# A change to a kernel

A Trainium2 kernel in raw Bass. Each change is traced through the code before it is run; then its result is given, and at the end why.

## The inputs

From the reference program:

~~~python
D_MODEL = 1024
BATCH = 1
SEQ = 1024
DEPTH = 2
DEC_BATCH = 1
DEC_SEQ = 32
PAST_LEN = 1024
CHUNK = 64
N_MEM = 256
NORM_EPS = 1e-6
NEG_INF = -1e30
N_EVEN = (DEPTH + 1) // 2
N_ODD = DEPTH // 2
GLA_HEADS = 4
GLA_DK = 64
GLA_DV = 128
GLA_QK = GLA_HEADS * GLA_DK
GLA_V = GLA_HEADS * GLA_DV
GLA_LR = 16
GLA_TAU = 16.0
SWA_HEADS = 8
SWA_KV_HEADS = 2
SWA_GROUP = SWA_HEADS // SWA_KV_HEADS
SWA_HD = 64
WINDOW = 128
WIN_CHUNKS = WINDOW // CHUNK
N_BUCKETS = 32
MAX_DIST = 128
AB_SIZES = (GLA_QK, GLA_QK, GLA_V, GLA_V, GLA_LR, SWA_HEADS * SWA_HD, SWA_KV_HEADS * SWA_HD, SWA_KV_HEADS * SWA_HD)
AB_SPLIT = tuple(int(s) for s in np.cumsum(AB_SIZES)[:-1])
AB_IN = int(sum(AB_SIZES))
AB_OUT = GLA_V + SWA_HEADS * SWA_HD
RW_HD = 64
RW_HEADS = D_MODEL // RW_HD
RW_DECAY_LORA = 64
RW_A_LORA = 64
RW_G_LORA = 128
RW_LN_EPS = 64e-5
X_HEADS = 4
X_HD = D_MODEL // X_HEADS
D_FF = ((8 * D_MODEL + 3 * 256 - 1) // (3 * 256)) * 256
f32 = jnp.float32
~~~

The reference program's inputs, by name, type and shape:

~~~text
x_prompt: float32 [1, 1024, 1024]
x_sample: float32 [1, 32, 1024]
cache_swa_k: float32 [1, 1, 128, 2, 64]
cache_swa_v: float32 [1, 1, 128, 2, 64]
state_gla: float32 [1, 1, 4, 64, 128]
state_rwkv: float32 [1, 1, 16, 64, 64]
state_shift: float32 [1, 1, 1024]
cache_mem_k: float32 [2, 1, 256, 4, 256]
cache_mem_v: float32 [2, 1, 256, 4, 256]
mem_prompt: float32 [1, 256, 1024]
rel_bias: float32 [32, 8]
norm_mix: float32 [2, 1024]
norm_xattn: float32 [2, 1024]
norm_ffn: float32 [2, 1024]
norm_mem: float32 [2, 1024]
norm_final: float32 [1024]
ab_w_in: float32 [1, 1024, 2320]
gla_w_a2: float32 [1, 16, 256]
gla_b_a: float32 [1, 256]
gla_onorm: float32 [1, 128]
swa_sink: float32 [1, 8]
ab_w_out: float32 [1, 1024, 1024]
rw_mu: float32 [1, 6, 1024]
rw_wr: float32 [1, 1024, 1024]
rw_wk: float32 [1, 1024, 1024]
rw_wv: float32 [1, 1024, 1024]
rw_wo: float32 [1, 1024, 1024]
rw_w0: float32 [1, 1024]
rw_w1: float32 [1, 1024, 64]
rw_w2: float32 [1, 64, 1024]
rw_a0: float32 [1, 1024]
rw_a1: float32 [1, 1024, 64]
rw_a2: float32 [1, 64, 1024]
rw_g1: float32 [1, 1024, 128]
rw_g2: float32 [1, 128, 1024]
rw_kk: float32 [1, 1024]
rw_ka: float32 [1, 1024]
rw_rk: float32 [1, 16, 64]
rw_lnx_w: float32 [1, 1024]
rw_lnx_b: float32 [1, 1024]
xa_wq: float32 [2, 1024, 1024]
xa_wk: float32 [2, 1024, 1024]
xa_wv: float32 [2, 1024, 1024]
xa_wo: float32 [2, 1024, 1024]
ffn_w1: float32 [2, 1024, 2816]
ffn_w3: float32 [2, 1024, 2816]
ffn_w2: float32 [2, 2816, 1024]
~~~

## The kernel

This version passes the check below. Parts that the changes do not touch are left out, as marked.

~~~python
from contextlib import ExitStack, contextmanager
import numpy as np
import concourse.bass as bass
from concourse import mybir
F32 = mybir.dt.float32
F32R = mybir.dt.float32r
ALU = mybir.AluOpType
ACT = mybir.ActivationFunctionType
AX = mybir.AxisListType
ds = bass.ds
P = 128
D = 1024
KT = D // P
SEQ = 1024
DEC = 32
TOK = SEQ + DEC
BLOCKS = 3
BLK = TOK // BLOCKS
C = 32
NCH = TOK // C
NPC = SEQ // C
# ... lines 22 to 25 left out
SWA_HEADS, SWA_KV, WINDOW, CHUNK = 8, 2, 128, 64
N_BUCKETS = 32
KEYS = WINDOW + CHUNK
NEG = -1e30
RH = 16
PAIRS = RH // 2
# ... lines 32 to 36 left out
EXT = WINDOW + SEQ + WINDOW + CHUNK
EXT_CACHE = WINDOW + SEQ
EXT_NEW = EXT_CACHE + WINDOW
SWA_CHUNKS = SEQ // CHUNK + 1
# ... lines 41 to 46 left out
def semaphore(nc, name):
# ... lines 48 to 60 left out
def split(nc, name, src, hi, lo, kt=KT):
    with semaphore(nc, f"{name}_highs") as highs, semaphore(nc, f"{name}_lows") as lows, nc.Block() as block:
# ... lines 63 to 74 left out
def gla_scan(nc, ps, tag, first, n, q, k, v, mask_d, dec, y, state_in, state_out, ident):
    nm, pairs, NH = f"gla{tag}", GLA_HEADS // 2, GLA_HEADS
    with ExitStack() as ctx:
        sb = lambda s, *shape: ctx.enter_context(nc.sbuf_tensor(f"{nm}_{s}", [P, *shape], F32))
        sem = lambda s: ctx.enter_context(semaphore(nc, f"{nm}_{s}"))
# ... lines 80 to 82 left out
        g, kt, vt = sb("g", 2, P), sb("kt", 2, pairs, P), sb("vt", 2, P)
        cleared, mask_in, init_in = sem("cleared"), sem("mask_in"), sem("init_in")
        kv_padded, q_padded, made = sem("kv_padded"), sem("q_padded"), sem("made")
        turned, g_out, kt_out, vt_out = sem("turned"), sem("g_out"), sem("kt_out"), sem("vt_out")
# ... lines 87 to 90 left out
        def _(sp):
            sp.dma_start(mask[:], mask_d).then_inc(mask_in, 16)
            if state_in is not None:
# ... lines 94 to 102 left out
        def _(pool):
# ... lines 104 to 106 left out
            def pad(c, i, s):
                at = ds(c * C + first * C, C)
                def heads(dst, src, done):
                    for h in range(2):
                        cols = dst[:, s].rearrange("r p (a t) -> r (p a) t", t=C)[:, h:h + 7:6, :]
                        nc.gpsimd.tensor_copy(cols, src[:, h, :, at]).then_inc(done, 1)
                pool.wait_ge(made, c + 1)
                heads(kp, k, kv_padded)
                nc.gpsimd.tensor_copy(vst[:, s], v[:, :, at]).then_inc(kv_padded, 1)
# ... lines 116 to 119 left out
        def _(pe):
            pe.sem_inc(used, 2)
            pe.sem_inc(made, 2)
            def make(c, i, s):
# ... lines 124 to 128 left out
                nc.tensor.transpose(ps[:, 2, 0:P], vst[:, s].rearrange("p h t -> p (h t)"), ident[:])\
                    .then_inc(turned, 1)
# ... lines 131 to 136 left out
            def scan(c, i, s):
# ... lines 138 to 141 left out
                for p in range(pairs):
                    mm = nc.tensor.matmul(ps[:, 4, p * P:(p + 1) * P], kt[:, s, p, :], vt[:, s, :], start=True,
# ... lines 144 to 148 left out
                nc.tensor.matmul(ps[:, 5, 0:P], vt[:, s, :], g[:, s, :], start=False, stop=True).then_inc(y_done, 1)
# ... lines 150 to 153 left out
        def _(dve):
            dve.sem_inc(g_out, 1)
            dve.wait_ge(mask_in, 16)
            if state_in is None:
# ... lines 158 to 174 left out
        def _(act):
# ... lines 176 to 178 left out
            def make(c, i, s):
                act.wait_ge(turned, c + 1)
                nc.scalar.activation(kt[:, s], ps[:, 1, 0:pairs * P].rearrange("p (a b) -> p a b", a=pairs),
                                     ACT.Copy).then_inc(kt_out, 1)
                nc.scalar.activation(vt[:, s], ps[:, 2, 0:P], ACT.Copy).then_inc(vt_out, 1)
# ... lines 184 to 188 left out
def delta_scan(nc, ps, a, ra_d, g_d, kbt_d, vt_d, tt_d, dec, y, p_out, s_out, x, x_d, ident):
    N, SLOTS = NPC + 1, 3
    with ExitStack() as ctx:
        sb = lambda s, *shape: ctx.enter_context(nc.sbuf_tensor(f"ds_{s}", [P, *shape], F32))
        sem = lambda s: ctx.enter_context(semaphore(nc, f"ds_{s}"))
        state = sb("state", 2, PAIRS, HD)
        turned = ctx.enter_context(nc.sbuf_tensor("ds_turned", [HD, 2, PAIRS, P], F32))
# ... lines 196 to 218 left out
        bank = lambda b, w=4: ps[:, b, 0:w * HD].rearrange("p (a i) -> p a i", i=HD)
        by_pair = lambda t: t.rearrange("i p (h j) -> i (p h) j", h=2)
        @block.sync
        def _(sp):
            sp.dma_start(of_head[:], a["c_heads"][1]).then_inc(heads_in, 16)
            sp.dma_start(by_pair(turned[:, 0]), a["state_rwkv"][0, 0].rearrange("h i j -> i h j")).then_inc(init_in, 16)
# ... lines 225 to 240 left out
            for n, dst in enumerate((p_out, s_out)):
                sp.dma_start(dst.rearrange("h i j -> i h j"), by_pair(turned[:, n])).then_inc(stored, 16)
# ... lines 243 to 257 left out
        def _(pe):
            pe.wait_ge(init_in, 16)
            for p in range(PAIRS):
                mm = nc.tensor.transpose(ps[:, 7, p * HD:(p + 1) * HD], turned[:, 0, p, :], ident[0:HD, 0:HD])
            mm.then_inc(init_turned, 1)
            side = (slice(0, HD), slice(HD, P))
            def z_part(q, lhs, rhs, start):
                for p in range(4 * q, 4 * q + 4):
                    at = p // 2 % 2 * HD
                    mm = nc.tensor.matmul(ps[side[p % 2], q, at:at + HD], lhs(p).rearrange("r h t -> r (h t)"), rhs(p),
                                          start=start and p < 4 * q + 2, stop=not start, skip_group_check=True)
                return mm
            def y_part(n, lhs, rhs, start):
                for p in range(PAIRS):
                    at = p // 2 * HD
                    mm = nc.tensor.matmul(ps[side[p % 2], 6 + n % 2, at:at + HD], lhs(p),
# ... lines 274 to 276 left out
            for n in range(N):
# ... lines 278 to 297 left out
                for q in range(2):
# ... lines 299 to 301 left out
                    for p in range(4 * q, 4 * q + 4):
                        for h in range(2):
                            r, at = side[p % 2], p // 2 % 2 * HD
                            mm = nc.tensor.matmul(ps[side[h], 2 + 2 * q + p % 2, at:at + HD], tt[r, l % SLOTS, h, sub, p // 2, :],
                                                  z[r, p // 2, :], start=True, stop=True)
                    mm.then_inc(u_done, 1)
                for q in range(2):
                    pe.wait_ge(u_out, 2 * n + q + 1)
                    for p in range(4 * q, 4 * q + 4):
                        for h in range(2):
                            r, at = side[h], p % 4 * HD
                            mm = nc.tensor.matmul(ps[r, 2 + 2 * q, at:at + HD], kbt[r, l % SLOTS, p, sub, :], vu[r, p, :],
# ... lines 314 to 316 left out
            pe.wait_ge(state_ready, 2 * N)
# ... lines 318 to 322 left out
        def _(dve):
# ... lines 324 to 336 left out
            for n in range(N):
# ... lines 338 to 355 left out
            for n in range(2):
                dve.wait_ge(end_turned, n + 1)
                nc.vector.tensor_copy(turned[:, n].rearrange("i (q a) j -> i q (a j)", q=2), ps[0:HD, 2 * n:2 * n + 2, :])\
                    .then_inc(end_out, 1)
        @block.scalar
        def _(act):
# ... lines 362 to 378 left out
            for n in range(N):
                if n + 1 < N:
                    open_out(n + 1)
                empty(n)
def gla_prep(nc, ab, gate, qh, kh, v, dec, keep_d, heads_d):
    with ExitStack() as ctx:
        sb = lambda s: ctx.enter_context(nc.sbuf_tensor(f"gp_{s}", [P, 2, TOK], F32))
        sem = lambda s: ctx.enter_context(semaphore(nc, f"gp_{s}"))
# ... lines 387 to 438 left out
def gla_post(nc, ps, ab, y, gain_d, ones):
    with ExitStack() as ctx:
        sb = lambda s, *shape: ctx.enter_context(nc.sbuf_tensor(f"go_{s}", [P, *shape], F32))
        sem = lambda s: ctx.enter_context(semaphore(nc, f"go_{s}"))
# ... lines 443 to 519 left out
EXT = WINDOW + SEQ + WINDOW + CHUNK
EXT_CACHE = WINDOW + SEQ
EXT_NEW = EXT_CACHE + WINDOW
SWA_CHUNKS = SEQ // CHUNK + 1
def front(nc, ps, a, o, x, h, rs, ident, ones):
    W, MT = 2 * P, NM // P
    with ExitStack() as ctx:
        sb = lambda s, *shape: ctx.enter_context(nc.sbuf_tensor(f"fr_{s}", [P, *shape], F32))
        half = lambda s, *shape: ctx.enter_context(nc.sbuf_tensor(f"fr_{s}", [P, *shape], F32R))
        sem = lambda s: ctx.enter_context(semaphore(nc, f"fr_{s}"))
# ... lines 530 to 536 left out
        turned, copied, highs, lows, products, emptied = (
            sem(s) for s in ("turned", "copied", "highs", "lows", "products", "emptied"))
# ... lines 539 to 545 left out
        N = len(units)
# ... lines 547 to 554 left out
        def _(sp):
            def load_tile(j):
                tok, src, _, _ = tiles[j]
                if j >= 2:
                    sp.wait_ge(turned, 2 * (j - 1))
# ... lines 560 to 576 left out
            for u in range(N):
                if u + 2 < len(tiles):
                    load_tile(u + 2)
                if u + 2 < N:
# ... lines 581 to 583 left out
            store(N - 1)
            for s in range(2):
                sp.wait_ge(stored[s], 16 * N // 2)
# ... lines 587 to 598 left out
        def _(pe):
            def turn(j):
                tok = tiles[j][0]
                pe.wait_ge(tile_in[j % 2], 16 * (j // 2 + 1))
                for hf in range(2):
# ... lines 604 to 609 left out
                    mm.then_inc(turned, 1)
# ... lines 611 to 643 left out
        def _(dve):
            def put(j):
                tok, _, dst, at = tiles[j]
                for hf in range(2):
                    dve.wait_ge(turned, 2 * j + hf + 1)
                    nc.vector.tensor_copy(dst[:, 4 * hf:4 * hf + 4, at:at + tok],
# ... lines 650 to 665 left out
            for u in range(N):
# ... lines 667 to 677 left out
                if u + 2 < N:
                    low(u + 2)
        @block.scalar
        def _(act):
# ... lines 682 to 705 left out
            for u in range(N):
# ... lines 707 to 731 left out
                if u + 2 < N:
                    high(u + 2)
def attend(nc, ps, name, q_d, first, n, tok, mk, mv, out, ident):
    mt = NM // P
    with ExitStack() as ctx:
        sb = lambda s, *shape: ctx.enter_context(nc.sbuf_tensor(f"{name}_{s}", [P, *shape], F32))
        sem = lambda s: ctx.enter_context(semaphore(nc, f"{name}_{s}"))
# ... lines 739 to 741 left out
        mem_in, k_turned, k_copied, used, scored, maxed, negated, exped, inverted, probs = (
            sem(s) for s in ("mem_in", "k_turned", "k_copied", "used", "scored", "maxed", "negated", "exped",
                             "inverted", "probs"))
        p_turned, p_copied, pr_free, o_done, o_out = (
            sem(s) for s in ("p_turned", "p_copied", "pr_free", "o_done", "o_out"))
# ... lines 747 to 762 left out
        def _(pe):
# ... lines 764 to 772 left out
            def scores(c, i, s):
                pe.wait_ge(q_in[s], 16 * i + 16)
                pe.wait_ge(exped, c + 1)
                for h in range(XH):
                    for d in range(2):
                        mm = nc.tensor.matmul(ps[0:tok, 2 * s + h // 2, h % 2 * NM:(h % 2 + 1) * NM],
                                              q[:, s, 2 * h + d, :], kt_[:, 2 * h + d, :],
                                              start=(d == 0), stop=(d == 1))
                mm.then_inc(scored, 1)
                pe.wait_ge(scored, c + 1)
                pe.sem_inc(used, 1)
            def values(c, i, s):
                pe.wait_ge(probs, c + 1)
                pe.wait_ge(p_copied, c + 1)
# ... lines 787 to 789 left out
                mm.then_inc(p_turned, 1)
                pe.wait_ge(p_copied, c + 2)
                pe.sem_inc(pr_free, 1)
                pe.wait_ge(vals_in, 16)
                pe.wait_ge(o_out, c + 1)
# ... lines 795 to 799 left out
                mm.then_inc(o_done, 1)
                pe.wait_ge(o_done, c + 1)
                pe.sem_inc(pt_free, 1)
            staggered(pe, n, scores, values)
        @block.vector
        def _(dve):
# ... lines 806 to 809 left out
            dve.sem_inc(o_out, 1)
            def before(c, i, s):
                dve.wait_ge(scored, c + 1)
                nc.vector.tensor_reduce(mx[0:tok, s], ps[0:tok, 2 * s:2 * s + 2, :]
                                        .rearrange("t b (h k) -> t (b h) k", h=2), AX.X, ALU.max).then_inc(maxed, 1)
                dve.wait_ge(maxed, c + 1)
                nc.vector.tensor_scalar(ng[0:tok, s], mx[0:tok, s], -(XD ** -0.5), None, ALU.mult)\
                    .then_inc(negated, 1)
            def after(c, i, s):
                dve.wait_ge(exped, c + 3)
                nc.vector.reciprocal(rc[0:tok, s], ls[0:tok, s]).then_inc(inverted, 1)
                dve.wait_ge(inverted, c + 1)
                nc.vector.tensor_tensor(pr[0:tok, s], pr[0:tok, s],
                                        rc[0:tok, s].rearrange("r (p o) -> r p o", o=1).broadcast_to([tok, XH, NM]),
                                        ALU.mult).then_inc(probs, 1)
            def put(c):
                dve.wait_ge(o_done, c + 1)
# ... lines 827 to 830 left out
                nc.vector.tensor_tensor(lo, o_, whole(hi), ALU.subtract).then_inc(o_out, 1)
            def step(c, i, s):
                before(c, i, s)
                after(c, i, s)
                put(c - 1)
            before(0, 0, 0)
            after(0, 0, 0)
# ... lines 838 to 842 left out
        def _(act):
            act.sem_inc(exped, 2)
            act.sem_inc(p_copied, 1)
            act.sem_inc(pr_free, 2)
            act.sem_inc(pt_free, 1)
            def exps(c, i, s):
                act.wait_ge(negated, c + 1)
                act.wait_ge(pr_free, c + 1)
                for h in range(XH):
                    op = nc.scalar.activation(pr[0:tok, s, h], ps[0:tok, 2 * s + h // 2, h % 2 * NM:(h % 2 + 1) * NM],
                                              ACT.Exp, bias=ng[0:tok, s, h:h + 1], scale=XD ** -0.5,
                                              accum_out=ls[0:tok, s, h:h + 1])
                op.then_inc(exped, 1)
            def turn(c):
                act.wait_ge(p_turned, c + 1)
                act.wait_ge(pt_free, c + 1)
                nc.scalar.activation(pt[:].rearrange("p (b j) t -> p b j t", b=2),
                                     ps[:, 4:6, 0:4 * tok].rearrange("p b (j t) -> p b j t", j=4), ACT.Copy)\
                    .then_inc(p_copied, 1)
            def step(c, i, s):
                turn(c - 1)
                exps(c, i, s)
            exps(0, 0, 0)
# ... lines 866 to 869 left out
class Weights:
    def __init__(self, nc, ctx, name, units, groups):
# ... lines 872 to 876 left out
        self.highs = ctx.enter_context(semaphore(nc, f"{name}_highs"))
        self.lows = ctx.enter_context(semaphore(nc, f"{name}_lows"))
# ... lines 879 to 905 left out
class Groups:
    def __init__(self, nc, ctx, name, ps, units, width=BLK, ring=2 * BLOCKS):
        self.nc, self.ps, self.width, self.ring = nc, ps, width, ring
        self.done = ctx.enter_context(semaphore(nc, f"{name}_groups"))
        self.emptied = [ctx.enter_context(semaphore(nc, f"{name}_emptied{i}")) for i in range(ring)]
# ... lines 911 to 915 left out
    def sum(self, pe, j, b, rhs, k0=0, k1=None):
        w, kt = self.weights, self.weights.units[j][1]
        k1 = k1 or kt
        at, before = self.place(j, b)
        if b == 0 and k0 == 0:
            pe.wait_ge(w.lows, j + 1)
        if before and k0 == 0:
            pe.wait_ge(self.emptied[at], before)
        bank = self.bank(j, b)
# ... lines 925 to 931 left out
    def wait_emptied(self, eng, j, b):
        at, before = self.place(j, b)
        eng.wait_ge(self.emptied[at], before + 1)
    def frees(self, op, j, b):
        return op.then_inc(self.emptied[self.place(j, b)[0]], 1)
class Rms:
    def __init__(self, nc, ctx, name, x, rs, ones, acc=None, sq=None):
        self.nc, self.x, self.rs, self.ones = nc, x, rs, ones
        sb = lambda s, *shape: ctx.enter_context(nc.sbuf_tensor(f"{name}_{s}", [P, *shape], F32))
        sem = lambda s: ctx.enter_context(semaphore(nc, f"{name}_{s}"))
        self.eps = sb("eps", 1)
        self.sq = sb("sq", 2, BLK) if sq is None else sq
        self.acc = sb("acc", TOK) if acc is None else acc
# ... lines 945 to 975 left out
        self.nc.scalar.activation(rs, bank, ACT.Ln, bias=self.eps[:], scale=1.0 / D).then_inc(self.logs, 1)
# ... lines 977 to 980 left out
class Norm(Rms):
    def __init__(self, nc, ctx, name, x, parts, gain, rs, ones):
# ... lines 983 to 985 left out
        self.gain_in, self.highs, self.lows = (ctx.enter_context(semaphore(nc, f"{name}_{s}"))
# ... lines 987 to 1090 left out
def out_and_feed(nc, ps, name, x, y2, wo, gain, w1, w3, w2, rs, ones, ahead=()):
    nf, part = DFF // P, 8
    parts = [(f0, min(part, nf - f0)) for f0 in range(0, nf, part)]
    with ExitStack() as ctx:
# ... lines 1095 to 1108 left out
        after = Rms(nc, ctx, f"{name}_after", x, rs, ones, norm.acc, norm.sq)
# ... lines 1110 to 1128 left out
        def _(pe):
# ... lines 1130 to 1145 left out
            for b in range(BLOCKS):
                after.total(pe, b, ps[:, 6 + b % 2, 0:BLK])
        @block.scalar
        def _(act):
# ... lines 1150 to 1159 left out
            for p, (f0, n) in enumerate(parts):
# ... lines 1161 to 1176 left out
                for u in range(KT):
                    weights.high(act, first[p] + 2 * n + u + 1)
                    if p == len(parts) - 1:
                        for b in range(BLOCKS):
                            groups.wait_emptied(act, first[p] + 2 * n + u, b)
                            after.square(act, u, b)
            for b in range(BLOCKS):
                after.scale(act, b, ps[:, 6 + b % 2, 0:BLK])
# ... lines 1185 to 1218 left out
        def _(pool):
            norm.set(pool)
            after.set(pool)
# ... lines 1222 to 1229 left out
            for u in range(KT):
                for b in range(BLOCKS):
                    after.add(pool, u, b)
# ... lines 1233 to 1236 left out
def after_mixer(nc, ps, a, o, x, l, split_y, wo, q_d, rs, ident, ones, ahead=()):
# ... lines 1238 to 1256 left out
def low_ranks(nc, ps, a, o, x, rs, x_d, cols, weights, parts, into, mix_d, pairones):
# ... lines 1258 to 1261 left out
    with ExitStack() as ctx:
        sb = lambda s, *shape: ctx.enter_context(nc.sbuf_tensor(f"lr_{s}", [P, *shape], F32))
        sem = lambda s: ctx.enter_context(semaphore(nc, f"lr_{s}"))
# ... lines 1265 to 1269 left out
        SLOTS = 5
# ... lines 1271 to 1283 left out
        count, before = [0] * SLOTS, []
        for n, (dst, u, b) in enumerate(tiles):
            before.append(count[n % SLOTS])
# ... lines 1287 to 1370 left out
        def _(act):
# ... lines 1372 to 1401 left out
            def put(n):
                dst, u, b = tiles[n]
                if n >= SLOTS:
                    act.wait_ge(stored[n % SLOTS], before[n])
# ... lines 1406 to 1444 left out
        def _(dve):
            def norm(b):
                for k in range(KT):
                    spans = [(b * BLK, (b + 1) * BLK, 1)] if b < BLOCKS - 1 else [(b * BLK, SEQ, 1), (SEQ, TOK, 2)]
                    for c0, c1, at in spans:
                        nc.vector.scalar_tensor_tensor(out=h[:, k, at + c0:at + c1], in0=x[:, k, c0:c1],
# ... lines 1451 to 1491 left out
        def _(pool):
# ... lines 1493 to 1495 left out
            for n, (w, there, name, lo, hi) in enumerate(((wa, 2, "w", 0, HD), (wg, 1, "g", 0, P))):
                pool.wait_ge(wa_in if w is wa else wg_in, 16 * there)
                scale(nc.gpsimd, w, 0, name, lo, hi).then_inc(mixed_w, 1)
                pool.wait_ge(mixed_w, n + 1)
                scale(nc.gpsimd, w, 1, name, lo, hi).then_inc(scaled_g if w is wg else scaled, 1)
# ... lines 1501 to 1510 left out
def tables(nc, ps, a, x, rs, groups, parts, w_d, a_d, r_d, mix_d, beta_d, ra_d, g_d, kbt_d, vt_d, lt_d, tt_d, bonus_d, dec, ident,
# ... lines 1512 to 1514 left out
    with ExitStack() as ctx:
        sb = lambda s, *shape: ctx.enter_context(nc.sbuf_tensor(f"tb_{s}", [P, *shape], F32))
        sem = lambda s: ctx.enter_context(semaphore(nc, f"tb_{s}"))
# ... lines 1518 to 1553 left out
        v_turned, vt_out, vt_stored = sem("v_turned"), sem("vt_out"), sem("vt_stored")
# ... lines 1555 to 1573 left out
        def tile_low(eng, ops, n):
            b, k = n // KT % BLOCKS, n % KT
            eng.wait_ge(part_highs, n + 1)
            at = slice(b * BLK, b * BLK + wide(b))
            ops.tensor_tensor(parts[1][:, k, at], ms[:, n % RING, 0:wide(b)], whole(parts[0][:, k, at]), ALU.subtract)\
# ... lines 1579 to 1705 left out
        def _(pe):
# ... lines 1707 to 1741 left out
            def turn(p):
                for b in range(BLOCKS):
                    groups.wait_emptied(pe, 2 * KT + p, b)
                for i in range(3):
# ... lines 1746 to 1755 left out
                    mm.then_inc(v_turned, 1)
# ... lines 1757 to 1785 left out
        def _(act):
# ... lines 1787 to 1807 left out
            def put_k(u, b):
# ... lines 1809 to 1813 left out
                for c0, c1, at in spans(b):
                    op = nc.scalar.activation(K[:, u % 2, c0:c1], bank[:, at:at + c1 - c0], ACT.Copy)
                groups.frees(op, KT + u, b)
            def put_v(u, b):
                if u == 0 and b == 0:
                    act.wait_ge(decayed, PAIRS)
                if u >= 2 and b == 0:
                    act.wait_ge(v_turned, 3 * (u - 1))
# ... lines 1822 to 1824 left out
                for c0, c1, at in spans(b):
                    op = nc.scalar.activation(V[:, u % 2, c0:c1], bank[:, at:at + c1 - c0], ACT.Copy)
# ... lines 1827 to 1865 left out
            def put_vt(p, i):
# ... lines 1867 to 1871 left out
                act.wait_ge(v_turned, 3 * p + i + 1)
# ... lines 1873 to 1875 left out
                if i == 2:
                    at = (c1 - c0) * HD
                    nc.scalar.activation(vts[0:C, c1, :], ps[0:C, 3 + i, at:at + HD], ACT.Copy)
                    nc.scalar.activation(vts[HD:HD + C, c1, :], ps[HD:HD + C, 3 + i, at:at + HD], ACT.Copy)\
# ... lines 1880 to 2064 left out
def delta_post(nc, ps, a, y, bonus_d, g_d, pairones):
    with ExitStack() as ctx:
        sb = lambda s, *shape: ctx.enter_context(nc.sbuf_tensor(f"do_{s}", [P, *shape], F32))
        sem = lambda s: ctx.enter_context(semaphore(nc, f"do_{s}"))
# ... lines 2069 to 2148 left out
def odd_layer(nc, ps, a, o, x, rs, ident, ones, mixed, cols):
# ... lines 2150 to 2153 left out
    vt_d = dram("vt", PAIRS, HD, NCH, HD)
# ... lines 2155 to 2183 left out
def finish(nc, ps, a, o, x, rs, ident):
    pieces = [(i * P, P, o["y_prompt"][0, i * P:(i + 1) * P, :]) for i in range(SEQ // P)]
    pieces.append((SEQ, DEC, o["y_sample"][0]))
    with nc.cleanup_on_exit(), ExitStack() as ctx:
# ... lines 2188 to 2190 left out
        gain_in, normed, turned, copied = (ctx.enter_context(semaphore(nc, f"fin_{s}")) for s in
                                           ("gain_in", "normed", "turned", "copied"))
# ... lines 2193 to 2203 left out
        def _(dve):
            dve.wait_ge(gain_in, 16)
            for i, (c0, tok, dst) in enumerate(pieces):
                if i >= 2:
                    dve.wait_ge(turned, 2 * i - 2)
# ... lines 2209 to 2215 left out
        def _(pe):
            for i, (c0, tok, dst) in enumerate(pieces):
                for q in range(2):
# ... lines 2219 to 2224 left out
                    mm.then_inc(turned, 1)
        @block.scalar
        def _(act):
            for i, (c0, tok, dst) in enumerate(pieces):
                if i >= 4:
                    act.wait_ge(stored[i % 4], 16 * (i // 4))
                for q in range(2):
                    act.wait_ge(turned, 2 * i + q + 1)
# ... lines 2233 to 2237 left out
def even_products(nc, ps, a, o, h, rs, ab, gate, y, ident):
    w = a["ab_w_in"][0]
    wk = w.rearrange("(k p) n -> p k n", p=P)
    table_d = nc.dram_tensor("bias_table", (SWA_HEADS, CHUNK * (KEYS + CHUNK)), F32, kind="Internal").ap()
    GLA0, NG, N = 7, 12, SWA_CHUNKS
    wide_ = KEYS + CHUNK
# ... lines 2244 to 2246 left out
    units = [(lambda dst, r=r: [(dst, wk[:, :, r:r + P])], KT) for r in (ROW_SK, ROW_SK + P)]
    units += [(lambda dst, u=u: load_sq(dst, u), KT) for u in range(4)]
    units.append((lambda dst: [(dst[:, :, 0:GLA_LR], wk[:, :, ROW_LR:ROW_LR + GLA_LR])], KT))
    units += [(lambda dst, u=u: [(dst, wk[:, :, u * P:(u + 1) * P])], KT) for u in range(NG)]
    with ExitStack() as ctx:
        sb = lambda s, *shape: ctx.enter_context(nc.sbuf_tensor(f"sw_{s}", [P, *shape], F32))
        sem = lambda s: ctx.enter_context(semaphore(nc, f"sw_{s}"))
        groups = Groups(nc, ctx, "ab", ps, units, BLK, BLOCKS)
        weights = groups.weights
        ext, q, bias, sink = sb("ext", 2, EXT), sb("q", 4, SEQ + CHUNK), sb("bias", 4, 4, KEYS), sb("sink", 4)
        vt, vt2, sc, pt, pt2 = sb("vt", 2, P), sb("vt2", 2, P), sb("sc", 2, 4, KEYS), sb("pt", 4 * P), sb("pt2", 4 * P)
        mx, ng, lsum, es, rc = (sb(s, 2, 4) for s in ("mx", "ng", "lsum", "es", "rc"))
        cache, stage, bcol = sb("cache", 2, P), sb("st", BLOCKS, BLK), sb("bcol", 2)
        rel = ctx.enter_context(nc.sbuf_tensor("rel", [N_BUCKETS, SWA_HEADS], F32))
        hot = ctx.enter_context(nc.sbuf_tensor("hot", [N_BUCKETS, wide_], F32))
        row = ctx.enter_context(nc.sbuf_tensor("bias_rows", [SWA_HEADS, wide_], F32))
        b = ctx.enter_context(nc.sbuf_tensor("gate_b", [GLA_LR, 2 * P], F32))
        low, new = y[0:GLA_LR, 0, :], y[:, 1, 0:4 * P].rearrange("p (n r) -> p n r", r=P)
        cleared, cache_in, cache_turned, cached, passed = (
            sem(s) for s in ("cleared", "cache_in", "cache_turned", "cached", "passed"))
        new_turned, new_copied, new_out = (sem(s) for s in ("new_turned", "new_copied", "new_out"))
        table_in, looked, row_set, table_out, spread, varied, sink_in, gate_in = (
            sem(s) for s in ("table_in", "looked", "row_set", "table_out", "spread", "varied", "sink_in", "gate_in"))
        gates, gate_out, gate_stored = sem("gates"), sem("gate_out"), sem("gate_stored")
# ... lines 2271 to 2287 stand in the diff
                    (3, 1, EXT_NEW, DEC, tokens(o["s_swa_v"])[WINDOW - DEC:])]
        @block.sync
        def _(sp):
            for i in range(2):
                sp.dma_start(cache[:, i], tokens(caches[i])).then_inc(cache_in, 16)
            sp.dma_start(rel[:], a["rel_bias"]).then_inc(table_in, 16)
            sp.dma_start(hot[:], a["c_bucket"]).then_inc(table_in, 16)
            heads = a["swa_sink"].rearrange("o (k p) -> k o p", k=SWA_KV)
            for k in range(SWA_KV):
                sp.dma_start(sink[HD * k:HD * k + HD, :], heads[k].broadcast_to([HD, 4])).then_inc(sink_in, 16)
            sp.dma_start(b[:], a["gla_w_a2"][0]).then_inc(gate_in, 16)
            sp.dma_start(bcol[:], a["gla_b_a"][0].rearrange("(t p) -> p t", p=P)).then_inc(gate_in, 16)
            for i in range(2):
                sp.dma_start(tokens(news[i])[0:WINDOW - DEC], tokens(caches[i])[DEC:WINDOW]).then_inc(passed, 16)
            sp.wait_ge(row_set, 1)
            sp.dma_start(table_d.rearrange("h (i x) -> h i x", i=CHUNK),
                         row[:].rearrange("h (o x) -> h o x", o=1).broadcast_to([SWA_HEADS, CHUNK, wide_])).then_inc(table_out, 16)
            sp.wait_ge(table_out, 16)
            skewed = table_d[:, CHUNK - 1:CHUNK - 1 + CHUNK * (wide_ - 1)].rearrange("h (i x) -> i h x", i=CHUNK)
            for k in range(SWA_KV):
                sp.dma_start(bias[HD * k:HD * (k + 1), 0], skewed[:, 4 * k:4 * k + 4, 0:KEYS]).then_inc(spread, 16)
            sp.wait_ge(new_copied, 4)
            for n, _, _, tok, dst in new_rows:
                sp.dma_start(dst, new[0:tok, n]).then_inc(new_out, 16)
            def store_gate(n):
                sp.wait_ge(gate_out, n + 1)
# ... lines 2314 to 2328 left out
        def _(pool):
            nc.gpsimd.memset(ext[:, :, 0:WINDOW], 0.0).then_inc(cleared, 1)
            nc.gpsimd.memset(ext[:, :, EXT_NEW + DEC:EXT], 0.0).then_inc(cleared, 1)
            nc.gpsimd.memset(q[:, :, TOK:SEQ + CHUNK], 0.0).then_inc(cleared, 1)
        @block.tensor
        def _(pe):
            def prelude():
                pe.wait_ge(table_in, 32)
                nc.tensor.matmul(ps[0:SWA_HEADS, 3, 0:wide_], rel[:], hot[:], start=True, stop=True).then_inc(looked, 1)
                pe.wait_ge(cache_in, 32)
                for i in range(2):
                    mm = nc.tensor.transpose(ps[:, 4, i * P:(i + 1) * P], cache[:, i], ident[:])
                mm.then_inc(cache_turned, 1)
            def turn_new():
                for j in range(2):
                    groups.wait_emptied(pe, j, BLOCKS - 1)
                for n, i, c0, tok, _ in new_rows:
                    mm = nc.tensor.transpose(ps[0:tok, 5, n * P:(n + 1) * P], ext[:, i, c0:c0 + tok], ident[:])
                mm.then_inc(new_turned, 1)
            def gate_tile(n):
                u, blk = n // BLOCKS, n % BLOCKS
                pe.wait_ge(gate_in, 32)
                groups.wait_emptied(pe, 6, blk)
                if n >= BLOCKS:
# ... lines 2353 to 2360 stand in the diff
                if c == 0:
                    pe.wait_ge(cached, 1)
                    pe.wait_ge(row_set, 1)
                    pe.wait_ge(cleared, 3)
                    for blk in range(BLOCKS):
# ... lines 2366 to 2385 stand in the diff
                    pe.wait_ge(p_copied, c)
                else:
                    pe.wait_ge(gate_out, 2 * BLOCKS)
                for p in range(4):
                    nc.tensor.transpose(ps[:, 5, p * P:(p + 1) * P], sc[:, c % 2, p, 0:P], ident[:])
                for p in range(4):
                    mm = nc.tensor.transpose(ps[0:CHUNK, 6, p * P:(p + 1) * P], sc[:, c % 2, p, P:KEYS], ident[:])
# ... lines 2393 to 2399 stand in the diff
                both2 = pt2[0:CHUNK, :].rearrange("r (p k q) -> r k p q", p=4, k=2)
                for k, r in enumerate(halves):
                    nc.tensor.matmul(ps[r, 7, 2 * P:4 * P], vt[:, c % 2, r], both[:, k], start=True, stop=False)
                for k, r in enumerate(halves):
                    mm = nc.tensor.matmul(ps[r, 7, 2 * P:4 * P], vt2[0:CHUNK, c % 2, r], both2[:, k], start=False, stop=True)
                mm.then_inc(o_done, 1)
            for j in range(GLA0):
                for blk in range(BLOCKS):
                    groups.sum(pe, j, blk, h)
                if j == 0:
                    prelude()
                if j == 2:
                    turn_new()
# ... lines 2413 to 2427 stand in the diff
            weights.low(dve, 1)
            def keys(j, blk):
                groups.wait_summed(dve, j, blk)
                bank = groups.bank(j, blk)
                new_ = SEQ - blk * BLK
                spans = [(0, BLK, WINDOW + blk * BLK)] if blk < BLOCKS - 1 else [(0, new_, WINDOW + blk * BLK),
                                                                                (new_, BLK, EXT_NEW)]
                for lo, hi, to in spans:
                    op = nc.vector.tensor_tensor(ext[:, j, to:to + hi - lo], bank[:, lo:hi],
                                                 rs[:, blk * BLK + lo:blk * BLK + hi], ALU.mult)
                groups.frees(op, j, blk)
            def bend(dst, j, blk, rows_=slice(0, P)):
                groups.wait_summed(dve, j, blk)
                return groups.frees(nc.vector.tensor_tensor(dst, groups.bank(j, blk)[rows_, :], rs[rows_, columns(blk)], ALU.mult),
                                    j, blk)
            def prelude():
                dve.wait_ge(looked, 1)
                nc.vector.tensor_copy(row[:], ps[0:SWA_HEADS, 3, 0:wide_]).then_inc(row_set, 1)
                dve.wait_ge(cache_turned, 1)
                nc.vector.tensor_copy(ext[:, :, EXT_CACHE:EXT_NEW], ps[:, 4, 0:2 * P].rearrange("p (n t) -> p n t", n=2))\
                    .then_inc(cached, 1)
            def copy_new():
                dve.wait_ge(new_turned, 1)
                for n, _, _, tok, _ in new_rows:
                    nc.vector.tensor_copy(new[0:tok, n], ps[0:tok, 5, n * P:(n + 1) * P]).then_inc(new_copied, 1)
            def vary():
                dve.wait_ge(spread, 16 * SWA_KV)
                for v in range(1, 4):
                    nc.vector.tensor_copy(bias[:, v], bias[:, 0]).then_inc(varied, 1)
                dve.wait_ge(varied, 3)
                for v, lo, hi in ((0, 0, WINDOW), (1, 0, WINDOW - CHUNK), (3, WINDOW + DEC, KEYS)):
                    nc.vector.tensor_scalar(bias[:, v, :, lo:hi], bias[:, v, :, lo:hi], NEG, None, ALU.add).then_inc(varied, 1)
            def before(c):
                s, v = c % 2, 0 if c == 0 else 1 if c == 1 else 3 if c == N - 1 else 2
                dve.wait_ge(scored, c + 1)
                if c == 0:
                    dve.wait_ge(varied, 6)
                    dve.wait_ge(sink_in, 32)
                nc.vector.scalar_tensor_tensor(out=sc[:, s].rearrange("r (b p) k -> r b (p k)", b=2),
                                               in0=ps[:, 3:5, 0:2 * KEYS], scalar=HD ** -0.5,
                                               in1=bias[:, v].rearrange("r (b p) k -> r b (p k)", b=2),
                                               op0=ALU.mult, op1=ALU.add).then_inc(biased, 1)
                dve.wait_ge(biased, c + 1)
                nc.vector.tensor_reduce(mx[:, s], sc[:, s], AX.X, ALU.max).then_inc(maxed, 1)
                dve.wait_ge(maxed, 2 * c + 1)
                nc.vector.tensor_tensor(mx[:, s], mx[:, s], sink[:], ALU.max).then_inc(maxed, 1)
# ... lines 2474 to 2482 stand in the diff
                nc.vector.tensor_tensor(lsum[:, s], lsum[:, s], es[:, s], ALU.add).then_inc(summed, 1)
                dve.wait_ge(summed, c + 1)
                nc.vector.reciprocal(rc[:, s], lsum[:, s]).then_inc(inverted, 1)
                dve.wait_ge(inverted, c + 1)
                nc.vector.tensor_tensor(sc[:, s], sc[:, s],
                                        rc[:, s].rearrange("r (p o) -> r p o", o=1).broadcast_to([P, 4, KEYS]), ALU.mult)\
                    .then_inc(probs, 1)
            def leave(c):
                dve.wait_ge(o_done, c + 1)
                if c == 0:
                    dve.wait_ge(gate_stored, 16 * 2 * BLOCKS)
                    dve.wait_ge(new_out, 64)
                t, width = (c * CHUNK, CHUNK) if c < N - 1 else (SEQ, DEC)
                nc.vector.tensor_copy(y[:, :, t:t + width], ps[:, 7, 2 * P:4 * P]
                                      .rearrange("r (p q) -> r p q", p=4)[:, :, 0:width]).then_inc(o_out, 1)
            for j in range(GLA0):
                if j:
                    weights.low(dve, j + 1)
                for blk in range(BLOCKS):
                    if j < 2:
                        keys(j, blk)
                    elif j < 6:
                        bend(q[:, j - 2, columns(blk)], j, blk)
                    else:
                        bend(low[:, columns(blk)], j, blk, slice(0, GLA_LR))
                if j == 0:
                    prelude()
                if j == 2:
                    copy_new()
                if j == 4:
                    vary()
            for i in range(HALVES):
                j, blk = GLA0 + i // 6, i // 2 % BLOCKS
                if i % 6 == 0:
                    weights.low(dve, j + 1)
                if i % 2:
# ... lines 2519 to 2531 stand in the diff
            weights.load(act, 0)
            weights.load(act, 1)
            weights.high(act, 0)
            weights.high(act, 1)
            def gate_tile(n):
                u, blk = n // BLOCKS, n % BLOCKS
                act.wait_ge(gates, n + 1)
                if n == 0:
                    act.wait_ge(gate_in, 32)
                nc.scalar.activation(y[:, 2 + u, columns(blk)], ps[:, 5 + n % BLOCKS, 0:BLK], ACT.Identity, bias=bcol[:, u:u + 1])\
                    .then_inc(gate_out, 1)
            def exps(c):
                s = c % 2
                act.wait_ge(negated, 2 * c + 2)
                for p in range(4):
                    nc.scalar.activation(sc[:, s, p], sc[:, s, p], ACT.Exp, bias=ng[:, s, p:p + 1], accum_out=lsum[:, s, p:p + 1])
                nc.scalar.activation(es[:, s], es[:, s], ACT.Exp).then_inc(exped, 1)
            def turned(c):
                act.wait_ge(p_turned, c + 1)
                nc.scalar.activation(pt[:], ps[:, 5, :], ACT.Copy)
                nc.scalar.activation(pt2[0:CHUNK, :], ps[0:CHUNK, 6, :], ACT.Copy).then_inc(p_copied, 1)
            for j in range(GLA0):
                if j:
                    weights.high(act, j + 1)
                weights.load(act, j + 2)
            for i in range(HALVES):
                j = GLA0 + i // 6
# ... lines 2559 to 2571 stand in the diff
            h2 = at_right.enter_context(nc.sbuf_tensor("h0", [P, 2, KT, TOK], F32R, side="right"))
            h = (h2[:, 0], h2[:, 1])
            with nc.cleanup_on_exit():
                front(nc, ps, a, o, x, h, rs, ident, ones)
            yb = mix.enter_context(nc.sbuf_tensor("o_b", [P, 4, TOK], F32))
            with nc.cleanup_on_exit():
                even_products(nc, ps, a, o, h, rs, ab, gate, yb, ident)
        ya = mix.enter_context(nc.sbuf_tensor("o_a", [P, 4, TOK], F32))
        dec = mix.enter_context(nc.sbuf_tensor("gla_dec", [P, 2, NCH], F32))
        with nc.cleanup_on_exit():
            with nc.sbuf_tensor("gla_qk", [P, 2, 2, 2, TOK], F32) as qk, nc.sbuf_tensor("gla_v", [P, 4, TOK], F32) as v:
                q, k = qk[:, 0], qk[:, 1]
                gla_prep(nc, ab, gate, q, k, v, dec, a["c_keep"], a["c_heads"])
                gla_scan(nc, ps, "p", 0, NPC, q, k, v, a["c_mask_gla"], dec, ya, None,
                         o["p_gla"][0, 0], ident)
                gla_scan(nc, ps, "s", NPC, 1, q, k, v, a["c_mask_gla"], dec, ya, a["state_gla"][0, 0],
                         o["s_gla"][0, 0], ident)
            gla_post(nc, ps, ab, ya, a["gla_onorm"][0], ones)
        wo = a["ab_w_out"][0]
        def load_out(u, dst):
            col = ds(u * P, P)
            half = wo[GLA_V:D, col].rearrange("(h p d) n -> h d p n", h=2, d=HD)
            return [(dst[:, 0:4, :], wo[0:GLA_V, col].rearrange("(k p) n -> p k n", p=P)),
                    (dst[0:HD, 4:8, :], half[0]), (dst[HD:P, 4:8, :], half[1])]
        def split_y(yh):
# ... lines 2597 to 2607 left out
def build(nc, a, o):
# ... lines 2609 to 2613 left out
    with ExitStack() as top:
        top.enter_context(nc.allow_non_contiguous_dma(reason="gain and bias columns, a few KB each"))
        ps = top.enter_context(nc.psum_tensor("ps", [P, 8, 512], F32))
        x = top.enter_context(nc.sbuf_tensor("x", [P, KT, TOK], F32))
        ident = top.enter_context(nc.sbuf_tensor("ident", [P, P], F32))
        ones = top.enter_context(nc.sbuf_tensor("ones", [P, P], F32))
        rs = top.enter_context(nc.sbuf_tensor("rs", [P, TOK], F32))
# ... lines 2621 to 2625 left out
def shape_constants():
# ... lines 2627 to 2641 left out
    rel = np.arange(KEYS + CHUNK) - (CHUNK - 1) - WINDOW
# ... lines 2643 to 2669 left out
~~~

## The check

Each version is built for the chip and then run in the instruction-level simulator with its race detector on. The run must end, and the outputs must be finite and agree with the reference within bounds. A version can fail by a data race, a semaphore race, a deadlock, NaN or inf, wrong values, a read of memory that it has not written, or a refusal by the build. The simulator fills memory that was never written with NaN and refuses most reads of bytes that still belong to an earlier tile. The race detector takes semaphore waits and drains, with what follows from them, as order. Queue order serves between TensorE's matmuls and transposes, except in the row-tile case below; on another engine it does not order a compute instruction's write after an earlier compute instruction's read, whatever the distance. It also counts as data races, when nothing orders them, two engines on one PSUM bank and 32-partition quadrant, reads included; two matmuls from different row tiles of one tiling mode into one bank and quadrant; and two Pool instructions in which different Q7 cores both read or both write the same 16 partitions, the cores being counted from each operand's start partition. A wait on an engine's compute instruction covers its earlier compute instructions. Most reads of SBUF or PSUM bytes last written under another tensor's name are refused, padding included.

## Change 1, to the kernel above

~~~diff
--- before.py
+++ after.py
@@ -2271,17 +2271,14 @@
         stored = [sem(f"stored{s}") for s in range(BLOCKS)]
         scored, biased, maxed, negated, exped, summed, inverted, probs = (
             sem(s) for s in ("scored", "biased", "maxed", "negated", "exped", "summed", "inverted", "probs"))
-        v_turned, v_copied, p_turned, p_copied, o_done, o_out = (
-            sem(s) for s in ("v_turned", "v_copied", "p_turned", "p_copied", "o_done", "o_out"))
+        v_copied, p_turned, p_copied, o_done, o_out = (
+            sem(s) for s in ("v_copied", "p_turned", "p_copied", "o_done", "o_out"))
         block = ctx.enter_context(nc.Block())
         caches, news = (a["cache_swa_k"], a["cache_swa_v"]), (o["s_swa_k"], o["s_swa_v"])
         tokens = lambda t: t[0, 0].rearrange("w h d -> w (h d)")
         halves = (slice(0, HD), slice(HD, P))
         at = lambda c: EXT_CACHE if c == N - 1 else c * CHUNK
-        scores_at = lambda i: (i - 1) // 4 if i % 4 == 1 and (i - 1) // 4 < N else None
-        turns_at = lambda i: (i - 6) // 4 if i % 4 == 2 and i >= 6 else None
-        meets_at = lambda i: (i - 7) // 4 if i % 4 == 3 and i >= 7 else None
-        leaves_at = lambda i: (i - 8) // 4 if i % 4 == 0 and i >= 8 else None
+        scores_at = lambda i: (i - 1) // 4 if i % 4 == 1 and (i - 1) // 4 <= N else None
         HALVES = 6 * NG
         new_rows = [(0, 0, SEQ, WINDOW, tokens(o["p_swa_k"])), (1, 1, SEQ, WINDOW, tokens(o["p_swa_v"])),
                     (2, 0, EXT_NEW, DEC, tokens(o["s_swa_k"])[WINDOW - DEC:]),
@@ -2353,8 +2350,6 @@
                     pe.wait_ge(gate_out, n - BLOCKS + 1)
                 elif n == 0:
                     pe.wait_ge(new_copied, 4)
-                elif n == 2:
-                    pe.wait_ge(v_copied, 1)
                 nc.tensor.matmul(ps[:, 5 + n % BLOCKS, 0:BLK], b[:, u * P:(u + 1) * P], low[:, columns(blk)], start=True,
                                  stop=True).then_inc(gates, 1)
             def scores(c):
@@ -2366,20 +2361,15 @@
                         groups.wait_emptied(pe, 5, blk)
                 else:
                     pe.wait_ge(biased, c)
+                    pe.wait_ge(v_copied, c)
                 for p in range(4):
                     for r in halves:
-                        mm = nc.tensor.matmul(ps[r, 3 + p // 2, p % 2 * KEYS:(p % 2 + 1) * KEYS],
+                        nc.tensor.matmul(ps[r, 3 + p // 2, p % 2 * KEYS:(p % 2 + 1) * KEYS],
                                               q[r, p, c * CHUNK:(c + 1) * CHUNK],
                                               ext[r, 0, at(c):at(c) + KEYS], start=True, stop=True)
-                mm.then_inc(scored, 1)
-                if c:
-                    pe.wait_ge(v_copied, c)
-                if c == 1:
-                    pe.wait_ge(gate_out, 2 * BLOCKS)
-                if c >= 2:
-                    pe.wait_ge(o_out, c - 1)
-                nc.tensor.transpose(ps[:, 7, 0:P], ext[:, 1, at(c):at(c) + P], ident[:])
-                nc.tensor.transpose(ps[0:CHUNK, 7, P:2 * P], ext[:, 1, at(c) + P:at(c) + KEYS], ident[:]).then_inc(v_turned, 1)
+                nc.tensor.transpose(ps[:, 3, 2 * KEYS:2 * KEYS + P], ext[:, 1, at(c):at(c) + P], ident[:])
+                nc.tensor.transpose(ps[0:CHUNK, 4, 2 * KEYS:2 * KEYS + P], ext[:, 1, at(c) + P:at(c) + KEYS], ident[:])\
+                    .then_inc(scored, 1)
             def turns(c):
                 pe.wait_ge(probs, c + 1)
                 if c:
@@ -2393,7 +2383,7 @@
                 mm.then_inc(p_turned, 1)
             def meets(c):
                 pe.wait_ge(p_copied, c + 1)
-                pe.wait_ge(v_copied, min(c + 2, N))
+                pe.wait_ge(v_copied, c + 1)
                 if c:
                     pe.wait_ge(o_out, c)
                 both = pt[:].rearrange("r (p k q) -> r k p q", p=4, k=2)
@@ -2413,15 +2403,16 @@
             for i in range(HALVES):
                 j, blk, part = GLA0 + i // 6, i // 2 % BLOCKS, i % 2
                 groups.sum(pe, j, blk, h, part * KT // 2, (part + 1) * KT // 2)
-                if scores_at(i) is not None:
-                    scores(scores_at(i))
-                if i in (3, 4):
+                c = scores_at(i)
+                if c:
+                    turns(c - 1)
+                if c is not None and c < N:
+                    scores(c)
+                if c:
+                    meets(c - 1)
+                if i in (2, 3):
                     for n in range(BLOCKS):
-                        gate_tile(BLOCKS * (i - 3) + n)
-                if turns_at(i) is not None:
-                    turns(turns_at(i))
-                if meets_at(i) is not None:
-                    meets(meets_at(i))
+                        gate_tile(BLOCKS * (i - 2) + n)
         @block.vector
         def _(dve):
             weights.low(dve, 0)
@@ -2474,9 +2465,8 @@
                 dve.wait_ge(maxed, 2 * c + 2)
                 nc.vector.tensor_scalar(ng[:, s], mx[:, s], -1.0, None, ALU.mult).then_inc(negated, 1)
                 nc.vector.tensor_tensor(es[:, s], sink[:], mx[:, s], ALU.subtract).then_inc(negated, 1)
-                dve.wait_ge(v_turned, c + 1)
-                nc.vector.tensor_copy(vt[:, s], ps[:, 7, 0:P])
-                nc.vector.tensor_copy(vt2[0:CHUNK, s], ps[0:CHUNK, 7, P:2 * P]).then_inc(v_copied, 1)
+                nc.vector.tensor_copy(vt[:, s], ps[:, 3, 2 * KEYS:2 * KEYS + P])
+                nc.vector.tensor_copy(vt2[0:CHUNK, s], ps[0:CHUNK, 4, 2 * KEYS:2 * KEYS + P]).then_inc(v_copied, 1)
             def after(c):
                 s = c % 2
                 dve.wait_ge(exped, c + 1)
@@ -2519,13 +2509,14 @@
                     if j > GLA0:
                         dve.wait_ge(stored[blk], 16 * (j - GLA0))
                     bend(stage[:, blk], j, blk)
-                if scores_at(i) is not None:
-                    before(scores_at(i))
-                if scores_at(i - 2) is not None:
-                    after(scores_at(i - 2))
-                if leaves_at(i) is not None:
-                    leave(leaves_at(i))
-            leave(N - 1)
+                c = scores_at(i)
+                if c is not None and c < N:
+                    before(c)
+                c = scores_at(i - 2)
+                if c:
+                    leave(c - 1)
+                if c is not None and c < N:
+                    after(c)
         @block.scalar
         def _(act):
             nc.scalar.preload_act_table_set(LN_EXP)
@@ -2559,13 +2550,14 @@
                 if i % 6 == 0:
                     weights.high(act, j + 1)
                     weights.load(act, j + 2)
-                if scores_at(i) is not None:
-                    exps(scores_at(i))
-                if i in (3, 4):
+                c = scores_at(i)
+                if c:
+                    turned(c - 1)
+                if c is not None and c < N:
+                    exps(c)
+                if i in (2, 3):
                     for n in range(BLOCKS):
-                        gate_tile(BLOCKS * (i - 3) + n)
-                if turns_at(i) is not None:
-                    turned(turns_at(i))
+                        gate_tile(BLOCKS * (i - 2) + n)
 def even_layer(nc, ps, a, o, x, rs, ident, ones, ab, gate, mixed, cols):
     with ExitStack() as mix:
         with ExitStack() as at_right:
~~~

### Trace

**Step 1. Hunks in order.**
- Declarations: `v_turned` goes; `turns_at`, `meets_at`, `leaves_at` go; `scores_at` now also returns N.
- `gate_tile` on TensorE: the wait `v_copied, 1` for n == 2 (bank 7) goes.
- `scores`: `v_copied, c` moves ahead of the matmuls; the waits on `gate_out` and `o_out` go; the two V transposes move from bank 7 to columns 384:512 of banks 3 and 4; `scored` rides on the last transpose.
- `meets`: waits `v_copied, c + 1`.
- TensorE loop: turns(c-1), scores(c), meets(c-1) at one i; gates at i = 2, 3.
- `before`: the V copies read banks 3 and 4, with no `v_turned` wait.
- VectorE loop: before(c) at i, then leave(c-1) and after(c) two halves later; the trailing `leave(N - 1)` goes.
- ScalarE loop: turned(c-1) then exps(c); gates at 2, 3.

**Step 2. Indices.** N = 17, HALVES = 72. `scores_at` gives 0 at i=1, 1 at i=5, 16 at i=65, 17 at i=69. TensorE at 69 runs turns(16) and meets(16) only. VectorE at i=71 sees `scores_at(69)` = 17 and runs leave(16). At i=0 and 1, the arguments -2 and -1 have remainders 2 and 3, so None. Every chunk 0..16 gets each of scores, before, exps, after, turns, turned, meets and leave once. `if c:` skips both None and 0, as needed.

**Step 3. Do the transposes fit in banks 3 and 4?** KEYS = 192, so scores fill columns 0:384; 384 + 128 = 512, exactly the bank. The first output is 128x128 at bank 3, the second 64x128 on partitions 0:64 of bank 4. Operands are fp32 in SBUF, output fp32 in PSUM. The start flag of a transpose clears written-bits of the bank, not data, as the Trainium skill's PSUM page says; each score matmul is `start=True, stop=True`, so no sum is open there. VectorE reads only ps[0:CHUNK, 4, 384:512], so the unwritten upper half is never touched.

**Step 4. Row tiles.** Score matmuls with r = 0:64 write partitions 0:64, and those with r = 64:128 write 64:128: two row tiles in different quadrants. The transposes use all 128 rows, which is another tiling mode, and write other columns. Is that pair a conflict? The check names different row tiles of one mode in one bank and quadrant; a full-row transpose is not one of the two 64-row tiles. The bytes are disjoint too. No conflict.

**Step 5. Does `scored` cover all reads?** The increment sits on the second transpose; matmuls complete in program order (TensorE page), and a wait covers earlier instructions. `before(c)` waits `scored, c + 1`, then reads ps[:, 3:5, 0:384] and later both V areas. The missing `v_turned` wait is thereby replaced.

**Step 6. Overwriting banks 3 and 4.** scores(1) waits `biased, 1` and `v_copied, 1`. `v_copied` is on the second copy, which covers the first. Both waits precede the first matmul, so TensorE never writes these banks during a VectorE read. For c=0, `cached` and `row_set` cover the prelude's reads of banks 4 and 3.

**Step 7. Bank 7 without the removed waits.** Gate tiles 2 and 5 write it; ScalarE reads it. Tile 5 waits `gate_out, 3`, which is the read of tile 2. meets(0) comes after turns(0), whose else branch waits `gate_out, 2 * BLOCKS` = 6. meets(c) then waits `o_out, c`, the previous read by leave. No transposes land there any more, so the dropped waits protected nothing that remains. Banks 5 and 6: turns(0) has the same gate wait; turns(c) waits `p_copied, c`. Tile 0 waits `new_copied, 4` for bank 5.

**Step 8. SBUF slots of two.** before(2) at VectorE i=9 overwrites vt[:, 0], vt2[:, 0] and sc[:, 0], read by TensorE in meets(0) and turns(0). leave(0) at VectorE i=7 waits `o_done, 1`, which follows both. In general leave(c-2) at 4c-1 precedes before(c) at 4c+1. `rc` slot: after(2) at i=11 rewrites what after(0)'s multiply read; probs 1, turns(0), meets(0) and leave(0) chain that read before it. `ng`, `mx`, `es`: after(0)'s `exped, 1` follows negated 2, and its `summed` wait follows the es read. `lsum`: ScalarE exps(2) waits negated 6, issued after after(0)'s `inverted` wait.

**Step 9. pt and pt2.** They have one slot. turned(1) waits `p_turned, 2`; TensorE issues turns(1) at i=9, after meets(0) at i=5, so the increment covers those reads. meets(c) waits `p_copied, c + 1` before reading.

**Step 10. Can the new grouping deadlock?** First trip: TensorE i=1 scores(0); VectorE before(0); ScalarE exps(0), then gates at 2 and 3; VectorE i=3 after(0) gives probs 1. TensorE i=5: turns(0) needs probs 1 and gate_out 6, both produced; scores(1) needs biased 1 and v_copied 1; meets(0) needs p_copied 1, and ScalarE i=5 runs turned(0) before exps(1). VectorE i=5 before(1) needs scored 2, not behind meets(0). VectorE i=7: leave(0) needs o_done 1, then after(1). TensorE i=9: probs 2, p_copied 1, later o_out 1, all from i=7 or earlier. Middle c=8: TensorE i=33 needs probs 8 and o_out 7 from VectorE i=31. Last: TensorE i=69 needs probs 17 and o_out 16 from VectorE i=67; ScalarE i=69 turned(16); VectorE i=71 leave(16) needs o_done 17. No cycle.

**Step 11. Group ring and weights.** VectorE empties the group of i=2,3 at i=3, before blocking in after(0); TensorE needs that bank at i=8. VectorE at i=7 empties its group before leave(0). At i=6 ScalarE's `weights.high` follows exps(1), which depends only on VectorE i=5; VectorE's low at 6 follows. TensorE needs unit 9's lows at i=12. The internals of Weights are left out, but no loop item now waits on a later one.

**Step 12. leave(0) and the stores.** It waits `gate_stored, 96` and `new_out, 64` before overwriting y's borrowed regions. It moved from i=8 to i=7, after that trip's bend; i=8 had no bend, so the same stages are ready to SP as before. SP's loop is left out. gate_out 6 needs only ScalarE i=3, so no earlier bend lacks it. TensorE's reads of `low` precede o_done 1.

**Step 13. Weighing.** No fault was found. The riskiest new access is the V copy out of banks 3 and 4 against the next scores; `pe.wait_ge(v_copied, c)` ahead of the matmuls closes it, and `scored` on the final transpose closes the other direction. Some doubt stays with the left-out SP loop and row-tile accounting. The forecast is a pass.

Verdict before the run: it passes the check (chance of passing: 90 in 100).

### Result

The version passed the check. It also gave the right result on a Trainium2 chip.

## Why change 1 passed

A near version failed with a data race:

~~~text
PsumBankConflict: PSUM bank conflict (core 0): DVE READ(ps) and the earlier PE WRITE(ps) both use PSUM bank 3, partitions 0-31, and nothing orders them: the earlier instruction is PE instruction #1419 and engine DVE is only synchronized with PE instructions through #1418.
Prior Instruction I-2290 :  PE Matmult out=[dt.float32@ps_set+1920:[[4096, 128], [1, 128]]] in=[dt.float32@ident_set:[[128, 128], [1, 128]], dt.float32@sw_ext_set+1344:[[2688, 128], [1, 128]]] start_tensor_calc=True stop_tensor_calc=True is_transpose=True tile_size=(128, 128) tile_position=(0, 0) 
[cut]
~~~

From that version to this one:

~~~diff
--- before.py
+++ after.py
@@ -2272,6 +2272,6 @@
         scored, biased, maxed, negated, exped, summed, inverted, probs = (
             sem(s) for s in ("scored", "biased", "maxed", "negated", "exped", "summed", "inverted", "probs"))
-        v_turned, v_copied, p_turned, p_copied, o_done, o_out = (
-            sem(s) for s in ("v_turned", "v_copied", "p_turned", "p_copied", "o_done", "o_out"))
+        v_copied, p_turned, p_copied, o_done, o_out = (
+            sem(s) for s in ("v_copied", "p_turned", "p_copied", "o_done", "o_out"))
         block = ctx.enter_context(nc.Block())
         caches, news = (a["cache_swa_k"], a["cache_swa_v"]), (o["s_swa_k"], o["s_swa_v"])
@@ -2365,11 +2365,10 @@
                 for p in range(4):
                     for r in halves:
-                        mm = nc.tensor.matmul(ps[r, 3 + p // 2, p % 2 * KEYS:(p % 2 + 1) * KEYS],
+                        nc.tensor.matmul(ps[r, 3 + p // 2, p % 2 * KEYS:(p % 2 + 1) * KEYS],
                                               q[r, p, c * CHUNK:(c + 1) * CHUNK],
                                               ext[r, 0, at(c):at(c) + KEYS], start=True, stop=True)
-                mm.then_inc(scored, 1)
                 nc.tensor.transpose(ps[:, 3, 2 * KEYS:2 * KEYS + P], ext[:, 1, at(c):at(c) + P], ident[:])
                 nc.tensor.transpose(ps[0:CHUNK, 4, 2 * KEYS:2 * KEYS + P], ext[:, 1, at(c) + P:at(c) + KEYS], ident[:])\
-                    .then_inc(v_turned, 1)
+                    .then_inc(scored, 1)
             def turns(c):
                 pe.wait_ge(probs, c + 1)
@@ -2467,5 +2466,4 @@
                 nc.vector.tensor_scalar(ng[:, s], mx[:, s], -1.0, None, ALU.mult).then_inc(negated, 1)
                 nc.vector.tensor_tensor(es[:, s], sink[:], mx[:, s], ALU.subtract).then_inc(negated, 1)
-                dve.wait_ge(v_turned, c + 1)
                 nc.vector.tensor_copy(vt[:, s], ps[:, 3, 2 * KEYS:2 * KEYS + P])
                 nc.vector.tensor_copy(vt2[0:CHUNK, s], ps[0:CHUNK, 4, 2 * KEYS:2 * KEYS + P]).then_inc(v_copied, 1)
~~~

The easiest place to break is the order of TensorE's last writes to banks 3 and 4 against VectorE's first read. The V transposes now share those banks with the scores, at columns 384:512, so one increment must cover both. It sits on the last transpose, `.then_inc(scored, 1)`. `before(c)` waits `scored, c + 1` before it reads `ps[:, 3:5, 0:2 * KEYS]`.

In the near version `mm.then_inc(scored, 1)` followed the last score matmul, and the transposes came after it with `v_turned`. VectorE could start on the scores while a transpose still wrote bank 3. The message names that transpose: offset 1920 is 3 × 512 + 384. It says VectorE is synchronized with PE only through #1418, one instruction short of #1419. The VectorE read is likely the `scalar_tensor_tensor`, since both V copies followed the `v_turned` wait. Disjoint columns do not help. The PSUM page makes any two engines on one bank and quadrant at once a collision, and the message applies the rule by bank and partitions.

In the other direction, `pe.wait_ge(biased, c)` and `pe.wait_ge(v_copied, c)` precede the matmuls of `scores(c)`, so the next writes follow both VectorE reads.

The trace in hindsight. The forecast was right. Step 5 decided it, with step 6 for the opposite direction: the increment on the second transpose orders every TensorE write to banks 3 and 4 before VectorE's reads. Recounted: 16 × 2 × 3 = 96 for `gate_stored`; chunk 16 is scored at i = 65, met at 69 and left at 71; `leave(6)` falls at i = 31. Step 11 rested on the left-out internals of `Weights`, and step 12 partly on SP's left-out loop; the pass settles both in the simulator, and the correct chip run agrees. Step 4's doubt about row tiles is settled for the checker by the same pass.

To carry over. When a second TensorE output is moved into a PSUM bank and quadrant that another engine reads, check that the wait ahead of this reader covers the last TensorE write to that bank and quadrant, whatever columns each access uses (an increment on that write or on a later TensorE matmul or transpose does), and that the next round of writes waits for the last read.
